# A change to a kernel

A Trainium2 kernel in raw Bass. Each change is traced through the code before it is run; then its result is given, and at the end why.

## The inputs

From the reference program:

~~~python
D_MODEL = 1024
BATCH = 1
SEQ = 256
DEPTH = 2
N_HEADS = 16
HEAD_DIM = D_MODEL // N_HEADS
N_KV_GROUPS = 4
HEADS_PER_GROUP = N_HEADS // N_KV_GROUPS
N_BRANCH = 3
CMP_LEN = 32
CMP_STRIDE = 16
CMP_HIDDEN = 4 * HEAD_DIM
SLC_LEN = 64
SLC_TOP_N = 16
WINDOW = 512
Q_BLOCK = 64
D_FF = 2816
CONV_WIDTH = 3
RMS_EPS = 1e-6
NEG_INF = -1e30
FORCE_SCORE = 1e30
GRID_W = 64
CTX_LEN = 256
N_MIXERS = 3
Q_BLOCK_2 = 128
ROPE_BASE = 10000.0
NORM_EPS = 1e-6
DIFF_DH = 64
DIFF_HEADS = D_MODEL // (2 * DIFF_DH)
GQA_DH = 128
GQA_HEADS = D_MODEL // GQA_DH
GQA_KV_HEADS = max(GQA_HEADS // 4, 1)
GQA_GROUP = GQA_HEADS // GQA_KV_HEADS
GLA_HEADS = 4
GLA_DK = D_MODEL // 2
GLA_DV = D_MODEL
GLA_DK_H = GLA_DK // GLA_HEADS
GLA_DV_H = GLA_DV // GLA_HEADS
GLA_GATE_RANK = 16
GLA_TAU = 16.0
GLA_CHUNK = 64
FFN_HIDDEN = ((8 * D_MODEL // 3 + 255) // 256) * 256
N_A = len(range(0, DEPTH, N_MIXERS))
N_B = len(range(1, DEPTH, N_MIXERS))
N_C = len(range(2, DEPTH, N_MIXERS))
def setup_inputs(seed=0):
    out = dict(first_inputs(seed))
    for name, value in second_inputs(seed + 1).items():
        if name != "x":
            out[name + "_2"] = value
    return out
def setup_inputs(seed=0):
    import zlib
    import numpy as np
    out = dict(_drawn_inputs(seed))
    spreads = {}
    factors = {'ada_b': 2.814,
     'kv_norm_g': 3.07,
     'kv_ada_b': 8.0,
     'cmp_pos': 3.199,
     'ada_b_2': 5.0,
     'norm1_g_2': 8.0,
     'norm2_g_2': 8.0,
     'diff_q_norm_2': 8.0,
     'diff_k_norm_2': 8.0,
     'diff_lambda_q1_2': 64.0,
     'diff_lambda_k1_2': 64.0,
     'diff_lambda_q2_2': 8.0,
     'diff_lambda_k2_2': 8.0,
     'diff_subln_2': 8.0,
     'gqa_q_norm_2': 8.0,
     'gqa_k_norm_2': 8.0}
    for name, (base, spread) in spreads.items():
        noise = np.random.default_rng([zlib.crc32(name.encode()), seed]).standard_normal(out[name].shape)
        drawn = base * np.exp(spread * noise) if base else spread * noise
        out[name] = jnp.asarray(drawn.astype(out[name].dtype))
    for name, factor in factors.items():
        out[name] = (out[name] * factor).astype(out[name].dtype)
    return out
~~~

## The kernel

This version passes the check below. Parts that the changes do not touch are left out, as marked.

~~~python
from contextlib import ExitStack, contextmanager
import concourse.bass as bass
import numpy as np
from concourse import mybir
F32 = mybir.dt.float32
F32R = mybir.dt.float32r
ALU = mybir.AluOpType
ACT = mybir.ActivationFunctionType
AX_X = mybir.AxisListType.X
P = 128
D = 1024
KC = D // P
SEQ = 256
FF = 2816
FC = FF // P
UNIT = 2048
WCOL = UNIT // KC
# ... lines 18 to 20 left out
DH = 64
HEADS = 16
GROUPS = 4
# ... lines 24 to 41 left out
    def done(self, ins, sem, label=None, by=1):
        ins.then_inc(sem, by)
        self.now[sem.name] = self.now.get(sem.name, 0) + by
        if label is not None:
            assert label not in self.marks, label
            self.marks[label] = self.now[sem.name]
    def at(self, label):
        return 1 if self.known is None else self.known[label]
def trace(nc, t, io, out, stop):
    ctx = ExitStack()
    with ctx:
# ... lines 53 to 61 left out
        h_hi = sb("h_hi", [P, KC * 512], F32R)
        h_lo = sb("h_lo", [P, KC * 512], F32R)
        mid = sb("mid", [P, FC * 512])
# ... lines 65 to 67 left out
        ident = sb("ident", [P, P])
# ... lines 69 to 74 left out
        cond = sb("cond", [P, 2, KC, 32])
        stat = sb("stat", [P, 32])
        w2 = sb("w2", [P, 4, DH])
        gsig = sb("gsig", [P, 2, 48])
        astat = sb("astat", [P, 2, 8, 4])
        bank_all = ctx.enter_context(nc.psum_tensor("bank", [P, 8, 512], F32))
        bank = [bank_all[:, i, :] for i in range(8)]
        norm_s = sb("norm_s", [P, 8, 8])
        q_scale = sb("q_scale", [P, KC])
# ... lines 84 to 106 left out
        pe_s = sem("pe_s")
        dve_s = sem("dve_s")
        act_s = sem("act_s")
# ... lines 110 to 116 left out
        for name in ("c", "c_2", "c_ctx_2", "ada_b", "kv_ada_b", "ada_b_2", "norm_g", "kv_norm_g", "norm1_g_2", "norm2_g_2",
# ... lines 118 to 121 left out
            if name == "cmp_pos":
                flat = flat.rearrange("a (r l) d -> (a r) (l d)", l=P // DH)
# ... lines 124 to 151 left out
        def bias_col(p):
            v = VECS[p]
            if v < 9:
                return col_at["ada_b"] + v * KC
            if v < 11:
                return col_at["kv_ada_b"] + (v - 9) * KC
            if v < 20:
                return col_at["ada_b"] + (v - 2) * KC
            return col_at["ada_b_2"] + (v - 20) * KC
# ... lines 161 to 169 left out
        def norm_col(layer, sub, which):
            return col_at["norm_g"] + ((layer * 3 + sub) * 2 + which) * KC
        plan = [("prologue",)]
        N = dict(unit=0, vec=2, chunk=0, bstep=0, silu=0, step=[0, 0, 0])
        def add(kind, w_in, w_out, T, nvec, v0, g_pre, g_post, weight, steps, parts, bsteps, Td=None):
            hb, slots = (2048, 0) if len(subs) in (4, 5, 6) else (0, 0 if (Td or T) == 512 else 2048)
            s = dict(n=len(subs), kind=kind, Td=Td or T, hb=hb, slots=slots, A=1 if len(subs) == 4 else 0, xb=0 if T == 256 and len(subs) not in (3, 4) else 4, cs=(1, 0) if kind == "diff" else (0, 1),
                     ks=[3, 4, 5, 6, 7, 0, 1, 2] if kind == "diff" else list(range(KC)), w_in=w_in, w_out=w_out, T=T, v=N["vec"], nvec=nvec, v0=v0, dv=len(subs) in (0, 1, 2, 4, 6, 8), u=N["unit"], c=N["chunk"],
# ... lines 178 to 199 left out
        add("gqa", io["gqa_w_in_2"][0], io["gqa_w_out_2"][0], 512, 0, 26, col_at["norm1_g_2"] + KC, None, one, 6, 1, 4, Td=256)
        add("ffn", io["ffn_w_gu_2"][1], io["ffn_w_down_2"][1], 256, 1, 29, col_at["norm2_g_2"] + KC, None, one, 11, 2, 11)
# ... lines 202 to 232 left out
        nsa_jobs = [(g, tt, br, N_CMP if br == 0 else (tt + 1) * P) for g in range(GROUPS)
                    for tt, br in ((0, 1), (0, 2), (0, 0), (1, 0), (1, 1), (1, 2))]
        nsa_first = {6 * g + 4 * tt: 2 * g + tt for g in range(GROUPS) for tt in range(2)}
        nsa_opens = {6 * g + 3 * tt: 2 * g + tt for g in range(GROUPS) for tt in range(2)}
        nsa_closes = {6 * g + 2 + 3 * tt: 2 * g + tt for g in range(GROUPS) for tt in range(2)}
        nsa_vec = {1 + n: (n // VEC_UNITS, n % VEC_UNITS) for n in range(6 * VEC_UNITS)}
        nsa_slots = []
        for J in range(len(nsa_jobs) + 3):
            if 0 <= J - 3 < len(nsa_jobs):
                nsa_slots += [("t", J - 3, kt) for kt in range((nsa_jobs[J - 3][3] + P - 1) // P)]
            if J - 1 in nsa_vec and nsa_vec[J - 1][1] == VEC_UNITS - 1:
                nsa_slots.append(("v", nsa_vec[J - 1][0], 0))
        nsa_slot = {x: n for n, x in enumerate(nsa_slots)}
        def after_kv(s):
            return s["n"] > 0 and subs[s["n"] - 1]["kind"] == "kv"
        def last_slot(i):
            return nsa_slot["t", i, (nsa_jobs[i][3] + P - 1) // P - 1]
# ... lines 250 to 254 left out
        ada_first = [ada[:, 0, :], ada[:, 1, :], flat_gate, stage[:, 2, :], mid[:, 0:UNIT], mid[:, 2 * UNIT:3 * UNIT], mid[:, 3 * UNIT:4 * UNIT],
# ... lines 256 to 259 left out
        class Wide:
            def __init__(w, s):
# ... lines 262 to 268 left out
                if w.diff:
                    w.kT = mid[:, 0:4096].rearrange("p (c t) -> p c t", t=512)
                    w.v = mid[:, 4096:8192].rearrange("p (k c) -> p k c", k=4)
                    w.qT = flat_ada.rearrange("p (c t) -> p c t", t=512)
                else:
                    w.qT = mid[:, 2048:4096].rearrange("p (c t) -> p c t", t=256)
                    w.kT = mid[:, 4096:5120].rearrange("p (c t) -> p c t", t=512)
                    w.v = mid[:, 5120:6144].rearrange("p (k c) -> p k c", k=4)
                w.sq = mid[:, 10240:11264]
# ... lines 278 to 281 left out
            def nat(w, n):
                return mid[:, 8192 + n % 2 * D:8192 + n % 2 * D + w.tiles(n) * WCOL]
# ... lines 284 to 291 left out
        probs_d = [[mid[:, 8192 + b * D + m_ * 512:8192 + b * D + (m_ + 1) * 512] for m_ in range(2)] for b in range(2)]
        probs_d += [[gate_b[:, b, m_ * 512:(m_ + 1) * 512] for m_ in range(2)] for b in range(2)]
        def d_max(J, m_=slice(0, 2)):
# ... lines 295 to 301 left out
        aT_d = [mid[:, 10240 + b * 512:10240 + (b + 1) * 512] for b in range(2)]
        probs_g = [mid[:, 6144 + b * 512:6144 + (b + 1) * 512] for b in range(2)]
        pT_g = [mid[:, 7168 + b * 512:7168 + (b + 1) * 512] for b in range(2)]
        lam_in = mid[:, 10240:10496].rearrange("p (k d) -> p k d", k=4)
# ... lines 306 to 319 left out
        def upd(h):
            return mid[:, h * 512:(h + 1) * 512]
        def junk(h):
            return silu_t[:, h, :]
        def xn(tt):
            o = (2 + tt) * D if tt < 2 else (6 + tt) * D
            return mid[:, o:o + D]
        def h32(s, k, tt):
            o = D if tt and not s["A"] else 4 * D
            return mid[:, o + k * P:o + (k + 1) * P]
# ... lines 330 to 333 left out
        def h32_group(s, k0, n, tt):
            o = D if tt and not s["A"] else 4 * D
            return mid[:, o + k0 * P:o + (k0 + n) * P].rearrange("p (k c) -> p k c", c=P)
# ... lines 337 to 339 left out
        def h32_pair(k):
            return mid[:, 6 * D + k * 256:6 * D + (k + 1) * 256].rearrange("p (t c) -> p t c", t=2)
# ... lines 342 to 346 left out
        def h_at(buf, s, k, tt, n=1):
# ... lines 348 to 366 left out
            return tight(s) and tt == 0 and k0 == 4
        KEEP = FC * 256
        at = [KEEP]
        def keep(*shape):
            n = int(np.prod(shape))
            a = mid[:, at[0]:at[0] + n]
            at[0] += n
            return a
        kT = keep(2, GROUPS, 256).rearrange("p (b g t) -> p b g t", b=2, g=GROUPS)
        vn = keep(2, 2, 256).rearrange("p (b k c) -> p b k c", b=2, k=2)
        kcT = keep(NB)
        vc = keep(GROUPS * DH)
        dist = keep(2, 256).rearrange("p (t s) -> p t s", t=2)
        dist_c = keep(2, N_CMP).rearrange("p (t s) -> p t s", t=2)
        seen_c = keep(2, N_CMP).rearrange("p (t s) -> p t s", t=2)
        kc2 = mid[:, 0:2 * GROUPS * 272].rearrange("p (k g t) -> p k g t", k=2, g=GROUPS)
        blk = mid[:, 2176:2176 + 2 * 16 * NB].rearrange("p (k c n) -> p k c n", k=2, c=16)
        hx, hx2, hx3, hg = (flat_diag[:, k * 256:(k + 1) * 256] for k in range(4))
        gT = hx2.rearrange("p (h n) -> p h n", h=2)
        def blk_in(kv, c):
            o = 2176 + (kv * 16 + c) * NB
            return mid[:, o:o + 64]
        def cmp_places(q, kv):
            if q == 0:
                return [(ada[:, kv, :], slice(0, 8), ada_landed[kv])]
            if kv == 0:
                return [(flat_gate, slice(0, 8), ada_landed[0])]
            return [(silu_t[:, :, :].rearrange("p h d -> p (h d)"), slice(0, 4), cmp_landed), (flat_diag, slice(4, 8), ada_landed[1])]
        def cmp_weight(q, kv, c):
            dst, cs, _ = [x for x in cmp_places(q, kv) if x[1].start <= c < x[1].stop][0]
            return dst[:, (c - cs.start) * 256:(c - cs.start + 1) * 256]
        qT = mid[:, 2048:4096].rearrange("p (c t) -> p c t", c=KC)
        probs = [a.rearrange("p (r s) -> p r s", r=R) for a in
                 (gate_b[:, 0, :], gate_b[:, 1, :], diag[:, :, :].rearrange("p h d -> p (h d)"),
                  silu_t[:, :, :].rearrange("p h d -> p (h d)"))]
        def n_stat(J, f):
            o = J % 8 * 32 + f * 4
            return w2[:, :, :].rearrange("p k d -> p (k d)")[:, o:o + R]
        def nsa_probs(J):
            g, tt, br, _ = nsa_jobs[J]
            if br == 0:
                return mid[:, 5120 + 64 * tt:5184 + 64 * tt].rearrange("p (r s) -> p r s", r=R)
            return probs[2 * tt + br - 1]
        def nsa_score(J, r):
            g, tt, br, nk = nsa_jobs[J]
# ... lines 412 to 418 stand in the diff
        iota_t = mid[:, 10240:10496].bitcast(mybir.dt.int32)
        block = ctx.enter_context(nc.Block())
        def load_rows(eng, some, landed_):
            n = 0
            for at, rows, flat in some:
                done = 0
                while done < rows:
                    k = min(rows - done, P - (at + done) % P)
                    r = (at + done) % P
                    c = (at + done) // P * P
                    eng.dma_start(diag[r:r + k, 0, c:c + P], flat[done:done + k, :]).then_inc(landed_, 16)
                    n += 16
                    done += k
            return n
        @block.sync
        def _(sp):
            def load_unit(u, src, k, i=None, per=0, n=None):
                s = u % RING
                if u >= RING or i is not None:
                    sp.wait_ge(lo_done, u - RING + 1 + (0 if i is None else i * per))
                dst = stage[:, s, 0:k * (n or UNIT // k)].rearrange("p (k n) -> p k n", k=k)
                sp.dma_start(dst, src).then_inc(w_landed[s], 16)
            def load_vec(v, src, j, half, i=None):
                for q in (2 * half, 2 * half + 1):
                    n = rv(v) * VEC_UNITS + q
                    s = n % ADA_RING
                    if v == subs[7]["v"] and i is None:
                        sp.wait_ge(pe_s, t.at(("ada", "free")))
                    if n < FIRST + ADA_RING and i is None:
                        sp.wait_ge(*ring_free(n - FIRST))
                    else:
                        back = ring_free(n - ADA_RING + (0 if i is None else VEC_UNITS))
                        per = 8 if back[0] is acc_s else VEC_UNITS
                        sp.wait_ge(back[0], back[1] if i is None else back[1] - per + i * per)
                    c0 = j * D if i is None else i * D + j * D
                    a = src[q * 2 * P:(q + 1) * 2 * P, bass.ds(c0, D)].rearrange("(k p) n -> p k n", p=P)
                    sp.dma_start(ada[:, s, :].rearrange("p (k n) -> p k n", k=2), a).then_inc(ada_landed[s], 16)
            def col_unit(w, c0):
                return w[:, bass.ds(c0, WCOL)].rearrange("(k p) n -> p k n", p=P)
            def row_unit(w, r0):
                return w[bass.ds(r0, 2 * P), :].rearrange("(k p) n -> p k n", p=P)
            t.marks["cond_rows"] = load_rows(sp, pieces[0:3], cond_landed)
            sp.dma_start(xs[:, 0:2, :], io["x"][0].rearrange("(t p) d -> p t d", p=P)).then_inc(x_landed, 16)
            for n in range(FIRST):
                src, j = ada_src(n // VEC_UNITS)
# ... lines 464 to 466 left out
            for k in range(RING):
                if k == 2:
                    sp.wait_ge(ada_used, 4)
                load_unit(k, subs[0]["w_in"][:, k % 2 * FF + k // 2 * WCOL:k % 2 * FF + (k // 2 + 1) * WCOL].rearrange("(k p) n -> p k n", p=P), KC)
# ... lines 471 to 507 left out
            for s in subs:
                u = s["u"]
                if s["kind"] == "ffn":
                    first = ada_src(s["v"])
                    later = ada_src(s["v"] + 1) if s["nvec"] > 1 else (None, 0)
                    def block3(k0, i):
                        for k in range(3):
                            c0 = k * WCOL if i is None else i * (3 * WCOL) + k * WCOL
                            c1 = FF + k * WCOL if i is None else i * (3 * WCOL) + (FF + k * WCOL)
                            if i is not None or u + 2 * k >= RING:
                                load_unit(u + 2 * k, col_unit(s["w_in"], c0), KC, i, 6)
                            if i is not None or u + 2 * k + 1 >= RING:
                                load_unit(u + 2 * k + 1, col_unit(s["w_in"], c1), KC, i, 6)
# ... lines 521 to 525 left out
                    for k in (9, 10):
                        load_unit(u + 2 * k, col_unit(s["w_in"], k * WCOL), KC)
                        load_unit(u + 2 * k + 1, col_unit(s["w_in"], FF + k * WCOL), KC)
# ... lines 529 to 531 left out
                elif s["kind"] == "conv":
# ... lines 533 to 535 left out
                    for n in range(12):
                        load_unit(u, col_unit(s["w_in"], (1, 2, 0)[n % 3] * D + n // 3 * WCOL), KC)
# ... lines 538 to 542 left out
                elif s["kind"] in ("kv", "nsa", "diff", "gqa"):
                    if s["kind"] in ("diff", "gqa"):
                        load_tables(s)
                    for k in range(s["units"]):
                        if s["kind"] == "nsa" and k == 4:
                            load_unit(u + k, s["w_in"][:, D:D + 48].rearrange("(k p) n -> p k n", p=P), KC, n=48)
                        else:
                            load_unit(u + k, col_unit(s["w_in"], k * WCOL), KC)
# ... lines 551 to 563 left out
        def _(pool):
# ... lines 565 to 567 left out
            t.done(g.memset(ident[:, :], 0.0), pool_s, "id0")
            pool.wait_ge(pool_s, t.at("id0"))
            t.done(g.affine_select(out=ident[:, :], in_=ident[:, :], compare_op=ALU.not_equal, fill=1.0, base=0,
                                   pattern=[[-1, P]], channel_multiplier=1), pool_s, "ident")
# ... lines 572 to 609 left out
            def nsa_pool(tag):
                for J, (g_, tt, br, nk) in enumerate(nsa_jobs):
                    pool.wait_ge(dve_s, t.at((tag, "coef", J)))
                    pr = nsa_probs(J)[:, :, 0:nk]
# ... lines 614 to 628 left out
        def _(act):
            a = nc.scalar
            def split(n, i=None, per=0):
# ... lines 632 to 638 left out
                a.copy(w_hi[:, s, :], stage[:, s, :]).then_inc(hi_done, 1)
            def mid_split(s, j, i=None, first=False):
# ... lines 641 to 660 left out
                a.copy(h_hi[:, o + slot * 2 * T:o + (slot + 1) * 2 * T], mid[:, bass.ds(c, 2 * T)]).then_inc(mhi_done, 1)
# ... lines 662 to 702 left out
            def hi(s, k0, n, tt):
                tag = f"s{s['n']}"
                act.wait_ge(act_s if on_act(s, k0, tt) else dve_s, t.at((tag, "h32", k0 + n - 1, tt)))
                t.done(a.copy(h_group(h_hi, s, k0, n, tt), h32_group(s, k0, n, tt)), act_s, (tag, "hi", k0, tt))
            def hi_pair(s, k, c):
# ... lines 708 to 710 left out
                t.done(a.copy(dst, h32_pair(k)), act_s, (tag, "hi", k, c))
# ... lines 712 to 716 left out
            def boundary(prev, s):
# ... lines 718 to 738 left out
                for tt in range(n_prev):
# ... lines 740 to 744 left out
                    if tight(s) and tt == 1:
                        act.wait_ge(dve_s, t.at((tag, "A", 0)))
                        for k in range(4, KC):
# ... lines 748 to 763 left out
            def table(func):
# ... lines 765 to 768 left out
                else:
                    act.wait_ge(pool_s, t.at("ident"))
                t.done(a.activation(stat[:, 26:27], ident[:, 0:1], func), act_s, ("table", n))
            def gate(s, tag, c):
                for h in range(2):
                    act.wait_ge(pe_s, t.at((tag, "gate", c, h)))
                    t.done(a.copy(gate_b[:, c, h * 512:(h + 1) * 512], gate_bank(s, h, c)[:, :]), act_s, (tag, "gateb", c, h))
            def kv_act(s, tag):
                u = s["u"]
                for n in range(6):
                    split(u + n + AHEAD)
                    if n in (0, 2) and s["n"] + 1 < len(subs):
                        for k0, m_ in groups(subs[s["n"] + 1], n // 2):
                            hi(subs[s["n"] + 1], k0, m_, n // 2)
                    if n in (2, 4):
                        for q in range(2):
                            act.wait_ge(*unit_part(s, tag, n, q))
                            for src in range(2):
                                for dst in range(2):
                                    ins = a.copy(kT[64 * dst:64 * dst + 64, n // 2 - 1, 2 * q + src, :],
                                                 bank[2 * (n % 2) + q][64 * src:64 * src + 64, 0:256])
                            t.done(ins, act_s, (tag, "ev", n, q))
                    elif n in (3, 5):
                        act.wait_ge(w_used, u + n + 1)
                        t.done(a.copy(vn[:, n // 2 - 1, :, :], bank[2 * (n % 2)][:, :].rearrange("p (k c) -> p k c", k=2)), act_s, (tag, "ev", n, 0))
            def cmp_act(j):
                if j == 0:
                    act.wait_ge(dve_s, t.at("cmp_gin"))
                    t.done(a.activation(hx2, hx3, ACT.Tanh, scale=GELU_SCALE), act_s, "cmp_tanh")
                elif j == 1:
                    act.wait_ge(pe_s, t.at("cmp_turned"))
                    t.done(a.copy(gT, bank[5][:, 0:256].rearrange("p (h n) -> p h n", h=2)), act_s, "cmp_gT")
                else:
                    act.wait_ge(pe_s, t.at("cmp_out"))
                    a.mul(kcT[0:64, :], bank[6][0:64, 0:NB], 0.5)
                    a.mul(kcT[64:128, :], bank[7][64:128, 0:NB], 0.5)
                    t.done(a.mul(vc[0:N_CMP, :], bank[4][0:N_CMP, 0:GROUPS * DH], 0.5), act_s, "cmp_kept")
            def nsa_act(s, tag):
                u = s["u"]
                act.wait_ge(dve_s, t.at("q_scale"))
                for n in range(4):
                    split(u + n + AHEAD)
                    for q in range(2):
                        act.wait_ge(*unit_part(s, tag, n, q))
                        t.done(a.activation(qT[:, 2 * n + q, :], bank[2 * (n % 2) + q][:, 0:256], ACT.Copy,
                                            scale=q_scale[:, 2 * n + q:2 * n + q + 1]), act_s, (tag, "ev", n, q))
                split(u + 4 + AHEAD)
                act.wait_ge(w_used, u + 5)
                t.done(a.activation(gsig[:, :, :], bank[0][:, 0:96].rearrange("p (t c) -> p t c", t=2), ACT.Exp, scale=-1.0), act_s, (tag, "gexp"))
                jobs = nsa_jobs
                for J in range(len(jobs) + 5):
                    if J < len(jobs):
                        g, tt, br, nk = jobs[J]
                        pr = nsa_probs(J)
                        act.wait_ge(dve_s, t.at((tag, "bias", J)))
                        if br == 0:
                            ins = a.activation(pr[:, :, 0:nk], pr[:, :, 0:nk], ACT.Exp, scale=-1.0)
                        else:
                            for r in range(R):
                                ins = a.activation(pr[:, r, 0:nk], pr[:, r, 0:nk], ACT.Exp, scale=-1.0,
                                                   bias=n_stat(J, 0)[:, r:r + 1], accum_out=n_stat(J, 1)[:, r:r + 1])
                        t.done(ins, act_s, (tag, "exp", J))
                    if 0 <= J - 3 < len(jobs):
                        i = J - 3
                        w = min(P, jobs[i][3])
                        n = nsa_slot["t", i, 0]
                        if i >= 2:
                            act.wait_ge(pe_s, t.at((tag, "pv", i - 2)))
                        act.wait_ge(pe_s, t.at((tag, "slot", n)))
                        t.done(a.copy(pT[i % 2][0:w, 0, :], bank[4 + n % 2][0:w, :]), act_s, (tag, "evac", n))
                    if J - 5 in nsa_closes:
# ... lines 840 to 849 stand in the diff
                w, u = Wide(s), s["u"]
                if w.diff:
                    act.wait_ge(dve_s, t.at((tag, "lsum")))
                    t.done(a.activation(stat[:, 28:30], stat[:, 28:30], ACT.Exp), act_s, (tag, "lexp"))
                for n in range(s["units"] + 1):
                    if n < s["units"]:
                        split(u + n + AHEAD)
                        nt = w.tiles(n)
                        halves = (1, 0) if w.diff and n == 0 else range(nt // 2)
                        for half in halves:
                            act.wait_ge(*unit_part(s, tag, n, half == halves[-1]))
                            b = w.out_bank(n, half)[:, :]
                            if n < w.nk:
                                if 2 <= n:
                                    act.wait_ge(pe_s, t.at((tag, "ut", n - 2)))
                                dst = w.nat(n)[:, half * 512:(half + 1) * 512]
                            else:
                                c0 = (n - w.nk) * WCOL
                                dst = w.v[:, 2 * half:2 * half + 2, c0:c0 + WCOL]
                                b = b.rearrange("p (k c) -> p k c", k=2)
                            t.done(a.copy(dst, b), act_s, (tag, "ev", n, half))
                        if n < w.nk:
                            if n:
                                act.wait_ge(dve_s, t.at((tag, "rsum", n - 1)))
                            act.wait_ge(act_s, t.at((tag, "ev", n, halves[-1])))
                            t.done(a.activation(w.sq[:, 0:nt * WCOL], w.nat(n), ACT.Square), act_s, (tag, "sq", n))
                            act.wait_ge(dve_s, t.at((tag, "rmean", n)))
                            k = nt * w.hh
                            t.done(a.activation(flat_astat[:, 32:32 + k], flat_astat[:, 16:16 + k], ACT.Sqrt), act_s, (tag, "rroot", n))
                    i = n - 1
                    if 0 <= i < w.nk:
                        act.wait_ge(pe_s, t.at((tag, "ut", i)))
                        for c in range(2):
                            k = w.tiles(i) * P
                            if w.diff and i == 0 and c == 0:
                                act.wait_ge(*ring_free(rv(s["v"] - 1) * VEC_UNITS + 3))
                            ins = a.copy(w.dest(i, c), bank[4 + c][:, 0:k])
                        t.done(ins, act_s, (tag, "evu", i))
                if w.diff:
                    diff_act(s, tag, w)
                else:
                    gqa_act(s, tag, w)
            def diff_act(s, tag, w):
                jobs = diff_jobs
                for J in range(len(jobs) + 4):
                    if 0 <= J - 3 < len(jobs):
# ... lines 896 to 898 left out
                        t.done(a.copy(aT_d[i % 2][:, 0:nk], bank[4 + i % 2][:, 0:nk]), act_s, (tag, "evT", i))
# ... lines 900 to 913 left out
                    if 0 <= J - 4 and jobs[J - 4][1] == 3:
                        h = jobs[J - 4][0]
                        act.wait_ge(pe_s, t.at((tag, "pv", J - 4)))
                        t.done(a.copy(w.qT[:, h, :], bank[6 + h % 2][:, :]), act_s, (tag, "evO", h))
# ... lines 918 to 924 left out
                for h in range(8):
                    act.wait_ge(pe_s, t.at((tag, "ot", h)))
                    t.done(a.activation(mid[:, h * 512:(h + 1) * 512], bank[h % 4][:, :], ACT.Copy, scale=SUBLN), act_s, (tag, "evo", h))
# ... lines 928 to 930 left out
            def gqa_act(s, tag, w):
                jobs = gqa_jobs
                for J in range(len(jobs) + 3):
# ... lines 934 to 940 left out
                    if 0 <= J - 2 < len(jobs):
                        i = J - 2
                        act.wait_ge(pe_s, t.at((tag, "jt", i)))
                        t.done(a.copy(pT_g[i % 2], bank[2 + i % 2][:, :]), act_s, (tag, "evT", i))
                    if 0 <= J - 3 and jobs[J - 3][1] == 1:
                        h = jobs[J - 3][0]
                        act.wait_ge(pe_s, t.at((tag, "pv", J - 3)))
                        t.done(a.copy(mid[:, h * 256:(h + 1) * 256], bank[4 + h % 2][:, 0:256]), act_s, (tag, "evO", h))
# ... lines 949 to 953 left out
            for b, name in enumerate(("c", "c_2")):
                a.activation(cond[:, b, :, 0], bank[7][:, col_at[name]:col_at[name] + KC], ACT.Silu)
            t.done(a.activation(cond[:, 1, :, 1], bank[7][:, col_at["c_ctx_2"]:col_at["c_ctx_2"] + KC], ACT.Silu), act_s, "cond")
# ... lines 957 to 1018 left out
        def _(dve):
# ... lines 1020 to 1026 left out
            def mid_split(s, j, i=None):
# ... lines 1028 to 1033 left out
                v.tensor_tensor(h_lo[:, r], mid[:, bass.ds(c, 2 * T)], h_hi[:, r].bitcast(F32), ALU.subtract).then_inc(mlo_done, 1)
# ... lines 1035 to 1171 left out
            def boundary(prev, s):
# ... lines 1173 to 1179 left out
                one = [lambda k=k, tt=tt: affine(s, k, tt, tag) for tt in range(2) for k in range(KC)]
# ... lines 1181 to 1206 left out
            def gate(s, tag, st):
# ... lines 1208 to 1215 left out
                for h in range(2):
                    if st:
                        dve.wait_ge(pe_s, t.at((tag, "gate", st - 1, h)))
                    for k in range(4):
                        ins = v.tensor_scalar(diag[:, h, k * P:(k + 1) * P], ident[:, :], gv[:, 4 * h + k:4 * h + k + 1], None, ALU.mult)
                    t.done(ins, dve_s, (tag, "diag", st, h))
            def kv_dve(s, tag):
                u = s["u"]
                for n in range(6):
                    split(u + n + AHEAD)
                    if n in (0, 2) and s["n"] + 1 < len(subs):
                        for k in range(KC):
# ... lines 1228 to 1257 left out
            def nsa_dve(s, tag):
# ... lines 1259 to 1271 left out
                for J in range(len(jobs) + 3):
                    if J < len(jobs):
                        g, tt, br, nk = jobs[J]
                        pr = nsa_probs(J)
                        d = dist_c[:, tt, :] if br == 0 else dist[:, tt, 0:nk]
                        if J >= 6:
                            dve.wait_ge(pe_s, t.at((tag, "slot", last_slot(J - 6))))
                        for r in range(R):
                            dve.wait_ge(pe_s, t.at((tag, "s", 2 * g + (tt if br else 0), r)))
# ... lines 1281 to 1283 left out
                        if br == 0:
# ... lines 1285 to 1291 left out
                    if J - 2 in nsa_vec and nsa_vec[J - 2][1] == VEC_UNITS - 1:
                        vi = nsa_vec[J - 2][0]
                        vec_col(s["v"] + vi, z=4 + nsa_slot["v", vi, 0] % 2)
                    if 0 <= J - 1 < len(jobs):
                        i = J - 1
                        g, tt, br, nk = jobs[i]
                        dve.wait_ge(act_s, t.at((tag, "exp", i)))
                        den = n_stat(i, 1)
                        if br == 0:
                            t.done(v.reduce_sum(den, nsa_probs(i)[:, :, 0:nk], AX_X), dve_s, (tag, "den", i))
# ... lines 1302 to 1306 left out
                        gate_ = gsig[:, tt, br * HEADS + g * R:br * HEADS + (g + 1) * R]
                        t.done(v.tensor_tensor(n_stat(i, 4), n_stat(i, 3), gate_, ALU.mult), dve_s, (tag, "coef", i))
                    if 0 <= J - 3 < len(jobs) and jobs[J - 3][3] > P:
                        i = J - 3
                        n = nsa_slot["t", i, 1]
                        if i >= 2:
                            dve.wait_ge(pe_s, t.at((tag, "pv", i - 2)))
                        dve.wait_ge(pe_s, t.at((tag, "slot", n)))
                        t.done(v.tensor_copy(pT[i % 2][:, 1, :], bank[4 + n % 2][:, :]), dve_s, (tag, "evac", n))
# ... lines 1316 to 1443 left out
            for c in range(KC):
                for half in range(2):
                    h = 2 * c + half
                    ins = v.memset(q_scale[64 * half:64 * half + 64, c:c + 1], DH ** -0.5 / slope(h // R, h % R))
# ... lines 1448 to 1455 left out
            for si, s in enumerate(subs):
# ... lines 1457 to 1466 left out
                if s["kind"] == "ffn":
                    def step(j, i=None):
# ... lines 1469 to 1472 left out
                        for q in range(2):
# ... lines 1474 to 1480 left out
                            v.tensor_tensor(mid[:, bass.ds(o, T)], silu_t[:, q, 0:T], bank[2 + q][:, 0:T], ALU.mult).then_inc(mid_done, 1)
# ... lines 1482 to 1508 left out
                elif s["kind"] == "conv":
                    w0 = col_at["a_conv"]
                    for j in range(4):
# ... lines 1512 to 1518 left out
                        for q in range(2):
# ... lines 1520 to 1535 left out
                            w = lambda m: cols[:, w0 + m * KC + k:w0 + m * KC + k + 1]
# ... lines 1537 to 1546 left out
                            v.tensor_tensor(mid[:, k * T:(k + 1) * T], y1, bank[6 + q][:, 0:256], ALU.mult).then_inc(mid_done, 1)
# ... lines 1548 to 1584 left out
        def _(pe):
            m = nc.tensor
            def vec_acc(vi, half, i=None, z0=4, qs=None):
                b = 0 if VECS[vi] < 20 else 1
                for q in qs or (2 * half, 2 * half + 1):
# ... lines 1590 to 1597 left out
                    for k in range(2):
                        for h in range(2):
                            z = 32 * (2 * k + h)
                            ins = m.matmul(bank[z0][z:z + 32, :], cond[:, b, 2 * q + k, :],
                                           src[:, k * D + h * 512:k * D + (h + 1) * 512],
                                           start=(q == 0), stop=(q == VEC_UNITS - 1), tile_position=(0, z))
# ... lines 1604 to 1612 left out
            def acc_sum(vi, z, i=None):
                pe.wait_ge(acc_s, acc_base(vi) + (8 if i is None else i * 8))
                pe.wait_ge(ada_col, rv(vi) + (0 if i is None else i - 1))
                for st in range(streams(vi)):
                    for c in range(KC):
# ... lines 1618 to 1620 left out
            def cols_product(s, dst, slot, q, first=False):
# ... lines 1622 to 1639 left out
                if first and T == 256:
                    for k in range(KC + 1):
                        if k < KC:
# ... lines 1643 to 1648 left out
                        if k:
# ... lines 1650 to 1654 left out
                            ins = m.matmul(dst[:, 0:T], wh, h_lo[:, h0:h0 + T], start=False, stop=(k == KC))
# ... lines 1656 to 1666 left out
            def turn(s, tt):
                tag = f"s{s['n']}"
                for h in range(2):
                    pe.wait_ge(*((dve_s if tight(s) else act_s, t.at((tag, "xnb", tt))) if h else (dve_s, t.at((tag, "xn", tt)))))
                    for k in range(4 * h, 4 * h + 4):
                        ins = m.transpose(xt(s, tt, k), xn(tt)[:, k * P:(k + 1) * P], ident[:, :])
# ... lines 1673 to 1802 left out
            def cmp_first(tag):
# ... lines 1804 to 1807 left out
                pe.wait_ge(pool_s, t.at(lo_mark(subs[4], KC - 1)))
                for q in range(2):
                    for c in range(KC):
                        for kv in range(2):
                            ins = m.matmul(bank[4][64 * kv:64 * kv + 64, 0:256], blk_in(kv, q * KC + c), cmp_weight(q, kv, c),
                                           start=(q == 0 and c == 0), stop=(q == 1 and c == KC - 1), tile_position=(0, 64 * kv))
                            if c == KC - 1:
                                ins.then_inc(ada_used, 1)
                m.matmul(bank[6][0:64, 0:64], ones[:, 0:64], ones[:, 0:64], start=True, stop=True).then_inc(ada_sum, 1)
            def cmp_turn():
                pe.wait_ge(ada_col, CMP_AT + 1)
                for hc in range(2):
                    ins = m.transpose(bank[5][:, hc * P:(hc + 1) * P], hg[:, hc * P:(hc + 1) * P], ident[:, :])
                t.done(ins, pe_s, "cmp_turned")
            def cmp_second():
                pe.wait_ge(act_s, t.at("cmp_gT"))
                pe.wait_ge(late_landed, 32)
                for half in range(2):
                    for hc in range(2):
                        m.matmul(bank[6 + half][64 * half:64 * half + 64, 0:NB], w2[:, hc, :], gT[:, hc, 0:NB],
                                 start=(hc == 0), stop=(hc == 1), tile_position=(0, 64 * half))
                for g in range(GROUPS):
                    for hc in range(2):
                        ins = m.matmul(bank[4][0:N_CMP, g * DH:(g + 1) * DH], gT[:, hc, 64 + g * N_CMP:64 + (g + 1) * N_CMP],
                                       w2[:, 2 + hc, :], start=(hc == 0), stop=(hc == 1))
                t.done(ins, pe_s, "cmp_out")
            def nsa_pe(s, tag):
                u, T = s["u"], s["T"]
                for n in range(4):
                    pe.wait_ge(lo_done, u + n + 1)
                    for q in range(2):
                        if n >= 2:
                            pe.wait_ge(act_s, t.at((tag, "ev", n - 2, q)))
                        ins = cols_product(s, bank[2 * (n % 2) + q], (u + n) % RING, q, n == 0 and q == 0)
                        if q:
                            ins.then_inc(w_used, 1)
                        else:
                            t.done(ins, pe_s, (tag, "pu", n))
                pe.wait_ge(lo_done, u + 5)
                pe.wait_ge(act_s, t.at((tag, "ev", 2, 0)))
                for tt in range(2):
                    ins = rows_product(s, tag, bank[0][:, 48 * tt:48 * tt + 48], (u + 4) % RING, tt, 48, False)
                ins.then_inc(w_used, 1)
                pe.wait_ge(act_s, t.at((tag, "ev", 3, 1)))
                pe.wait_ge(act_s, t.at((tag, "gexp")))
                jobs = nsa_jobs
                def free_slot(n):
                    if n >= 2:
                        what, i, kt = nsa_slots[n - 2]
                        if what == "v":
                            pe.wait_ge(ada_col, rv(s["v"] + i) + 1)
                        else:
                            pe.wait_ge(dve_s if kt else act_s, t.at((tag, "evac", n - 2)))
                for J in range(len(jobs) + 4):
                    if J in nsa_first:
                        K = nsa_first[J]
                        g, tt, br, nk = jobs[J]
                        for r in range(R):
                            half, c = 64 * (r % 2), 2 * g + r // 2
                            if J:
                                pe.wait_ge(dve_s, t.at((tag, "least", J - 1, r)))
                            ins = m.matmul(bank[r][:, 0:2 * nk].rearrange("p (b n) -> p b n", b=2), qT[half:half + 64, c, tt * P:(tt + 1) * P],
                                           kT[half:half + 64, :, g, 0:nk], start=True, stop=True)
                            if tt == 0:
                                for tc in range(2):
                                    ins = m.matmul(bank[r][:, 256 + 16 * tc:256 + 16 * tc + N_CMP], qT[half:half + 64, c, tc * P:(tc + 1) * P],
                                                   kcT[half:half + 64, g * N_CMP:(g + 1) * N_CMP], start=True, stop=True)
                            t.done(ins, pe_s, (tag, "s", K, r))
                    if 0 <= J - 3 < len(jobs):
                        i = J - 3
                        g, tt, br, nk = jobs[i]
                        pe.wait_ge(pool_s, t.at((tag, "scaled", i)))
                        for kt in range((nk + P - 1) // P):
                            n = nsa_slot["t", i, kt]
# ... lines 1882 to 1888 stand in the diff
                        g, tt, br, nk = jobs[i]
                        K = 2 * g + tt
                        n_kt = (nk + P - 1) // P
                        pe.wait_ge(act_s, t.at((tag, "evac", nsa_slot["t", i, 0])))
                        if n_kt > 1:
                            pe.wait_ge(dve_s, t.at((tag, "evac", nsa_slot["t", i, 1])))
                        if i in nsa_opens and K >= 2:
                            pe.wait_ge(act_s, t.at((tag, "o", K - 2)))
# ... lines 1897 to 1904 stand in the diff
                        free_slot(n)
                        vec_sum(s["v"] + nsa_vec[J - 1][0], z=4 + n % 2)
                    if J in nsa_vec:
                        vi, q = s["v"] + nsa_vec[J][0], nsa_vec[J][1]
                        if q == 0 and vi > s["v"]:
                            pe.wait_ge(ada_rowed, rowed(rv(vi - 1)))
                        vec_acc(vi, None, z0=7, qs=(q,))
            def wide_pe(s, tag):
                w, u = Wide(s), s["u"]
                for n in range(s["units"] + 1):
                    if n < s["units"]:
                        pe.wait_ge(lo_done, u + n + 1)
                        nt = w.tiles(n)
                        order = (2, 3, 0, 1) if w.diff and n == 0 else range(nt)
                        if n == 1 and not w.diff:
                            pe.wait_ge(dve_s, t.at(lo_mark(s, s["ks"][-1], s["cs"][1])))
                        for tt in order:
                            half = tt // 2
                            if n >= 2 and tt % 2 == 0 and half < w.tiles(n - 2) // 2:
                                pe.wait_ge(act_s, t.at((tag, "ev", n - 2, half)))
                            ins = rows_product(s, tag, w.out_bank(n, half)[:, tt % 2 * WCOL:(tt % 2 + 1) * WCOL],
                                               (u + n) % RING, tt, WCOL, n == 0 and tt % 2 == 0)
                            if tt == order[-1]:
                                ins.then_inc(w_used, 1)
                            elif tt % 2:
                                t.done(ins, pe_s, (tag, "pu", n))
                            if w.diff and n == 0 and tt == 2:
                                turn(s, 1)
                    i = n - 1
                    if 0 <= i < w.nk:
                        pe.wait_ge(dve_s, t.at((tag, "rope", i)))
                        if i:
                            pe.wait_ge(act_s, t.at((tag, "evu", i - 1)))
                        for c in range(2):
                            for tt in range(w.tiles(i)):
                                o = tt * WCOL + c * P
                                ins = m.transpose(bank[4 + c][:, tt * P:(tt + 1) * P], w.nat(i)[:, o:o + P], ident[:, :])
                        t.done(ins, pe_s, (tag, "ut", i))
                n = s["units"] - 1
                for k in (n - 1, n):
                    pe.wait_ge(act_s, t.at((tag, "ev", k, 1)))
                pe.wait_ge(act_s, t.at((tag, "evu", w.nk - 1)))
                jobs = diff_jobs if w.diff else gqa_jobs
                lag = 3 if w.diff else 2
                for J in range(len(jobs) + lag + 1):
                    if J < len(jobs):
                        h, tt, k0 = jobs[J]
                        b = J % 2
                        if J >= 2:
                            pe.wait_ge(act_s, t.at((tag, "exp", J - 2)))
                        if w.diff:
                            for m_ in range(2):
                                r = slice(64 * m_, 64 * m_ + 64)
                                ins = m.matmul(bank[2 * b + m_][:, 0:(4 - k0) * P], w.qT[r, h, tt * P:(tt + 1) * P],
                                               w.kT[r, h, k0 * P:512], start=True, stop=True)
# ... lines 1960 to 1962 left out
                    if 0 <= J - lag < len(jobs):
# ... lines 1964 to 1969 left out
                        for kt in range(4 - k0):
                            ins = m.transpose(dst[:, kt * P:(kt + 1) * P], src[:, kt * P:(kt + 1) * P], ident[:, :])
# ... lines 1972 to 1975 left out
                    if 0 <= J - lag - 1:
# ... lines 1977 to 1981 left out
                        for kt in range(4 - k0):
                            fl = dict(start=(kt == 0), stop=(kt == 3 - k0))
                            if w.diff:
                                ins = m.matmul(bank[6 + h % 2][:, tt * P:(tt + 1) * P], aT_d[i % 2][:, kt * P:(kt + 1) * P],
                                               w.v[:, k0 + kt, h * P:(h + 1) * P], **fl)
                            else:
                                ins = m.matmul(bank[4 + h % 2][:, tt * P:(tt + 1) * P], w.v[:, kt, h // 4 * P:(h // 4 + 1) * P],
                                               pT_g[i % 2][:, kt * P:(kt + 1) * P], **fl)
                        t.done(ins, pe_s, (tag, "pv", i))
                if w.diff:
                    gate(s, tag, 1)
                    for h in range(8):
# ... lines 1994 to 1998 left out
                        for tt in range(4):
                            ins = m.transpose(bank[h % 4][:, tt * P:(tt + 1) * P], w.qT[:, h, tt * P:(tt + 1) * P], ident[:, :])
# ... lines 2001 to 2005 left out
            pe.wait_ge(pool_s, t.at("ident"))
            n_c = pieces[3][0]
            t.done(m.transpose(bank[7][:, 0:n_c], diag[0:n_c, 0, 0:P], ident[0:n_c, 0:n_c]), pe_s, "cond_t")
# ... lines 2009 to 2013 left out
            for b in range((ncol + P - 1) // P):
                rows = min(P, ncol - b * P)
                ins = m.transpose(bank[6][:, b * P:b * P + rows], diag[0:rows, 0, b * P:(b + 1) * P], ident[0:rows, 0:rows])
# ... lines 2017 to 2135 left out
~~~

## The check

Each version is built for the chip and then run in the instruction-level simulator with its race detector on. The run must end, and the outputs must be finite and agree with the reference within bounds. A version can fail by a data race, a semaphore race, a deadlock, NaN or inf, wrong values, a read of memory that it has not written, or a refusal by the build. The simulator fills memory that was never written with NaN and refuses most reads of bytes that still belong to an earlier tile. The race detector takes semaphore waits and drains, with what follows from them, as order. Queue order serves between TensorE's matmuls and transposes, except in the row-tile case below; on another engine it does not order a compute instruction's write after an earlier compute instruction's read, whatever the distance. It also counts as data races, when nothing orders them, two engines on one PSUM bank and 32-partition quadrant, reads included; two matmuls from different row tiles of one tiling mode into one bank and quadrant; and two Pool instructions in which different Q7 cores both read or both write the same 16 partitions, the cores being counted from each operand's start partition. A wait on an engine's compute instruction covers its earlier compute instructions. Most reads of SBUF or PSUM bytes last written under another tensor's name are refused, padding included.

## Change 1, to the kernel above

~~~diff
--- before.py
+++ after.py
@@ -412,7 +412,9 @@
             o = 256 + 16 * tt if br == 0 else (br - 1) * nk
             return bank[r][:, o:o + nk]
         def o_bank(K):
-            return bank[6][64 * (K % 2):64 * (K % 2) + 64, :]
+            return bank[6][:, 256 * (K % 2):256 * (K % 2) + 256]
+        def turned_at(r):
+            return (r % 2 * 2 + r // 2) * P
         pT = [mid[:, o:o + 1024].rearrange("p (k n) -> p k n", k=2) for o in (10240, 4096)]
         assert at[0] <= 9700
         conv_t = mid[:, 9700:9700 + 2 * 258].rearrange("p (q t) -> p q t", q=2)
@@ -840,10 +842,8 @@
                         K = nsa_closes[J - 5]
                         g, tt = K // 2, K % 2
                         act.wait_ge(pe_s, t.at((tag, "pv", J - 5)))
-                        for e in range(2):
-                            o = mid[64 * e:64 * e + 64, 0:2048].rearrange("p (c t) -> p c t", c=KC)[:, 2 * g:2 * g + 2, tt * P:(tt + 1) * P]
-                            ins = a.copy(o, o_bank(K).rearrange("p (c e q) -> p e c q", c=2, e=2)[:, e])
-                        t.done(ins, act_s, (tag, "o", K))
+                        o = mid[:, 0:2048].rearrange("p (c t) -> p c t", c=KC)[:, 2 * g:2 * g + 2, tt * P:(tt + 1) * P]
+                        t.done(a.copy(o, o_bank(K).rearrange("p (c q) -> p c q", c=2)), act_s, (tag, "o", K))
                     if J == 12:
                         mid_split(s, 0)
             def wide_act(s, tag):
@@ -1882,7 +1882,7 @@
                             w = min(P, nk - kt * P)
                             free_slot(n)
                             for r in range(R):
-                                ins = m.transpose(bank[4 + n % 2][0:w, r * P:(r + 1) * P], nsa_probs(i)[:, r, kt * P:kt * P + w], ident[:, :])
+                                ins = m.transpose(bank[4 + n % 2][0:w, turned_at(r):turned_at(r) + P], nsa_probs(i)[:, r, kt * P:kt * P + w], ident[:, :])
                             t.done(ins, pe_s, (tag, "slot", n))
                     if 0 <= J - 4 < len(jobs):
                         i = J - 4
@@ -1897,8 +1897,10 @@
                         for kt in range(n_kt):
                             w = min(P, nk - kt * P)
                             vals = vc[0:w, g * DH:(g + 1) * DH] if br == 0 else vn[:, br - 1, kt, g * DH:(g + 1) * DH]
-                            ins = m.matmul(o_bank(K), vals, pT[i % 2][0:w, kt, :], start=(i in nsa_opens and kt == 0),
-                                           stop=(i in nsa_closes and kt == n_kt - 1), tile_position=(0, 64 * (K % 2)))
+                            for e in range(2):
+                                ins = m.matmul(o_bank(K)[64 * e:64 * e + 64, :], vals, pT[i % 2][0:w, kt, 256 * e:256 * e + 256],
+                                               start=(i in nsa_opens and kt == 0), stop=(i in nsa_closes and kt == n_kt - 1),
+                                               tile_position=(0, 64 * e))
                         t.done(ins, pe_s, (tag, "pv", i))
                     if J - 1 in nsa_vec and nsa_vec[J - 1][1] == VEC_UNITS - 1:
                         n = nsa_slot["v", nsa_vec[J - 1][0], 0]
~~~

### Trace

1. The diff, hunk by hunk.
- Hunk 1: `o_bank(K)` changes from 64 partitions by 512 columns of bank 6 (half chosen by K%2) to all 128 partitions by 256 columns (columns 0-255 or 256-511 by K%2). New `turned_at(r)` gives a column offset.
- Hunk 2: the ACT copy of a finished output becomes one instruction on 128 partitions into `mid[:, 0:2048]`, signalled as `(tag, "o", K)`.
- Hunk 3: the PE transposes of probabilities write bank 4 or 5 at `turned_at(r)`.
- Hunk 4: the PV product becomes two matmuls, e=0 and e=1, each 64 output partitions by 256 columns, with `tile_position=(0, 64 * e)`.

2. Head placement. `turned_at` gives r=0→0, r=1→256, r=2→128, r=3→384, a permutation of four 128-wide pieces inside 512 columns. Both evacuations copy the whole bank into `pT`, so `pT[..., 256e:256e+256]` holds heads r=e and r=e+2. The product for e goes to partitions 64e. Its columns are (c, q) with r=2c+e. The old copy sent (c, e) to partition 64e and chunk 2g+c. The new copy sends partition 64e, piece c, to chunk 2g+c as well. Is any head misplaced? For r=1, e=1 and c=0: it lands in partitions 64-127, chunk 2g, exactly where `qT[half:half + 64, c]` held that head (half=64, c=2g). Values agree.

3. Shapes and operands. For e=1 the output is `bank[6][64:128, 256*(K%2):...]`, 64 by 256, the stationary operand is w by 64, and the moving one w by 256. The start partition 64 matches column tile 64, and 256 fp32 columns stay in one bank. The copy reads 128 by (2,128) and writes 128 by (2,128) at pitch 256. These are legal. In the br=0 jobs w is N_CMP for both e, row origin 0, so the pair differs only in column tile, which may share a bank.

4. Accumulation bits. K even and K odd now share all four quadrants of bank 6. A start clears the whole 2 KiB bank on the written quadrants, as the Trainium skill's PSUM page states. Does K+1's start damage K's sum? The job list gives opens at 6g+3tt = 3K and closes at 3K+2. So K=0 owns jobs 0,1,2 and K=1 owns jobs 3,4,5; PE issues them in job order. K=0 has had its last matmul at job 2 before job 3 starts. Only bits are cleared, and data in columns 0-255 remain. Inside a group, e=0 clears quadrants 0-1 and e=1 clears quadrants 2-3, each only at kt=0 of the opening job. This closes without fault.

5. Reuse of the same columns. K=2 opens at job 6 and writes columns 0-255 again. `if i in nsa_opens and K >= 2: pe.wait_ge(act_s, t.at((tag, "o", K - 2)))` waits for the copy of K=0. Byte reuse is covered.

6. Bank sharing between engines is a separate question. Previously K=0 lay in quadrants 0-1 and K=1 in quadrants 2-3, so ACT reading K while PE wrote K+1 met different quadrants. Now ACT reads partitions 0-127 of bank 6 for K while PE writes partitions 0-127 of bank 6 for K+1. The columns are disjoint, but the collision unit is bank by quadrant. What orders the two?

7. First trip, K=0. ACT iteration J=7 has J-5=2 in `nsa_closes`. It waits `(tag, "pv", 2)` and then copies. So the copy comes after job 2. On the PE, job 3 is the next PV, at PE iteration J=7. Its waits before the matmuls are:
- `(tag, "evac", nsa_slot["t", 3, 0])`. ACT makes this at its iteration J=6 (J-3=3), before the copy at J=7.
- Job 3 is br=0, so n_kt is 1 and there is no DVE wait.
- It opens K=1, and `K >= 2` is false, so no "o" wait.
Nothing there names the copy `("o", 0)`.

8. Indirect chains in PE iteration 7. The transposes of job 4 come first: they wait `scaled` 4, which waits `coef` 4, which waits `exp` 4, made by ACT at J=4. `free_slot` waits the evacuation of the slot two back, which belongs to job 3 or earlier or to a vector sum; an ACT evacuation of job 3 is at J=6. Vector work waits on `ada_col`, made outside this ACT iteration as far as the printed lines show; the vec lines themselves are partly left out. The score branch of iteration 7 does not run, since 7 is not in `nsa_first` (0, 4, 6, 10, ...). None reaches ACT's copy at J=7. So matmuls of job 3 write bank 6, quadrants 0-3, with no order against the copy that reads them.

9. Could the copy be ordered before through time? Both follow pv 2: ACT's copy is released by it, and PE goes on to job 3 once its evacuation is ready. ACT at J=7 also evacuates job 4 before the copy, and that waits for `slot` of job 4, made in PE iteration 7 just before the PV of job 3. So PE's PV of job 3 and ACT's evacuation plus copy start from nearly the same point. Job 4 is likewise unordered: it waits only for ACT's evacuation of 4, which stands ahead of the copy in iteration 7. Job 5 waits for the evacuation at J=8, after the copy.

10. Middle trip, K=3: it closes at job 11, and the copy is in ACT iteration 16. Job 12 opens K=4 and waits `("o", 2)`, made in iteration 13, and evacuation 12, made in iteration 15. The copy of K=3 is again open against jobs 12 and 13. Last trip, K=7: it closes at job 23, the copy is at ACT J=28, and no PV follows it in this loop. The opening wait is two groups back, which now is one group too far for a shared quadrant.

11. Other places. The copy writes `mid[:, 0:2048]`, the same bytes as before, and the old pair's mark is kept by a single copy. `ins` of the PV is now the e=1 matmul of the last kt; matmuls complete in program order, so `pv` covers e=0. The transposes keep their `free_slot` wait. No deadlock arises, since no wait was added or removed.

12. Weighing. Placement, accumulation and operand rules hold. The one fault is the bank 6 conflict: ACT reading group K against TensorE writing group K+1, from K=0 on, with no wait between them. The Trainium skill's PSUM page says such access collides even at disjoint columns, and the race detector counts it. The forecast is a data race, first at the copy of K=0 against the matmuls of job 3.

Verdict before the run: it fails with a data race (chance of passing: 3 in 100).

### Result

The version failed with a data race.

~~~text
PsumBankConflict: PSUM bank conflict (core 0): PE WRITE(bank) and the earlier Activation READ(bank) both use PSUM bank 6, partitions 0-31, and nothing orders them: the earlier instruction is Activation instruction #451 and engine PE is only synchronized with Activation instructions through #445.
Prior Instruction I-2602 : ACT TensorCopy wait:S[pe_s]>=71 out=[dt.float32@mid_set:[[11264, 128], [256, 2], [1, 128]]] in=[dt.float32@bank_set+3072:[[4096, 128], [1, 256]]]  update:S[act_s]++1
Current Instruction I-14089 :  PE Matmult wait:S[act_s]>=171 out=[dt.float32@bank_set+3328:[[4096, 64], [1, 256]]] in=[dt.float32@mid_set+4096:[[11264, 15], [1, 256]], dt.float32@mid_set+8764:[[11264, 15], [1, 64]]] start_tensor_calc=True stop_tensor_calc=False tile_size=(32, 64) tile_position=(0, 0) 
~~~

## Trying a fix

Steps 6 to 9 found it: Activation #451 reads columns 0-255 of bank 6 for K=0, while the PE matmul at +3328, column 256, opens K=1 with job 3's 15 rows, synchronized only through #445. Every opening from K=1 needs the copy of K-1.

~~~diff
--- before.py
+++ after.py
@@ -1893,6 +1893,6 @@
                         if n_kt > 1:
                             pe.wait_ge(dve_s, t.at((tag, "evac", nsa_slot["t", i, 1])))
-                        if i in nsa_opens and K >= 2:
-                            pe.wait_ge(act_s, t.at((tag, "o", K - 2)))
+                        if i in nsa_opens and K >= 1:
+                            pe.wait_ge(act_s, t.at((tag, "o", K - 1)))
                         for kt in range(n_kt):
                             w = min(P, nk - kt * P)
~~~

The wait orders all of group K after the copy of K-1, and the copy of K-2 precedes that. The risk is a deadlock: PE opens K in iteration 3K+4, where ACT makes the copy. ACT first needs the scores and the transposes of job 3K+1, both issued before this PV, and pv 3K-1, issued earlier, so no cycle shows. A left-out wait in mid_split, or a hidden later user of bank 6, remains a small risk. Chance of passing: 88 in 100.

The patched version passed the check.

The pass confirms that the new wait orders each group after the previous copy and brings no deadlock, whatever `mid_split` waits for; the patched version was not run on a chip. It cures the fault and keeps the full-height banks, paired matmuls and single copy. It gives up the overlap of K's first matmuls with the copy of K-1, so the two column halves no longer buy overlap.

## Why change 1 failed

The rule comes from the check's terms and the Trainium skill's PSUM page: two engines may not use one bank and quadrant together, even at disjoint columns. Before the change, K and K+1 had separate 64-partition halves, so the wait for `("o", K - 2)` was enough. The page measured TensorE writes against ScalarE reads as `PSUM_COLLISION` with wrong reads on trn2. A chip is exposed to harm whenever the two overlap; this kernel was not run there.

The trace in hindsight. The forecast of the trace was right, and steps 6 to 8 decided it.

One detail in step 9 is false: job 4 "waits only for ACT's evacuation of 4". With nk = 256, n_kt is 2, so it also waits on `dve_s` for `nsa_slot["t", 4, 1]`. The printed waits of that DVE evacuation do not lead back to the copy, so job 4 stays unordered as far as the printed lines show; the message itself speaks only of job 3.

The recounts of opens 3K, closes 3K+2, and copies in ACT iterations 7, 13, 16 and 28 hold. Step 8 rested partly on left-out vector lines; the message settles that nothing there orders the copy of K=0 before job 3. The patched version keeps the head placement and paired matmuls of steps 2 to 4, which settles those for the check.

To carry over. When a PSUM accumulator moves from separate partition halves to separate column halves of one bank, recheck every wait that was spaced by the old double buffering: the next group's first matmul must be ordered after the previous group's read, by a wait of its own or by what follows from other waits, because disjoint columns do not separate engines.
